# A change to a kernel

A Trainium2 kernel in raw Bass. Each change is traced through the code before it is run; then its result is given, and at the end why.

## The inputs

From the reference program:

~~~python
D_MODEL = 2048
BATCH = 1
SEQ = 512
DEPTH = 2
N_MIXERS = 2
N_A_LAYERS = (DEPTH + 1) // 2
N_B_LAYERS = DEPTH // 2
EPS = 1e-6
EXPAND = 2
CHUNK = 128
A_WIDTH = EXPAND * D_MODEL
A_GROUPS = 16
A_GROUP_DIM = A_WIDTH // A_GROUPS
B_HEAD_DIM = 128
B_HEADS = D_MODEL // B_HEAD_DIM
B_WIDTH = B_HEADS * B_HEAD_DIM
Q_BLOCK = 128
FORGET_BIAS_MEAN = 3.0
kernel_name = "hybrid_gmlp_fox_interleaved"
_drawn_inputs = setup_inputs
def setup_inputs(seed: int = 0) -> dict:
    key = jax.random.key(seed)
    ks = jax.random.split(key, 13)
    f32 = jnp.float32
    x = jax.random.normal(ks[0], (BATCH, SEQ, D_MODEL), f32)
    a_norm_g = 1.0 + 0.05 * jax.random.normal(ks[1], (N_A_LAYERS, D_MODEL), f32)
    a_w_in = jax.random.normal(ks[2], (N_A_LAYERS, D_MODEL, 3 * A_WIDTH), f32) * D_MODEL ** -0.5
    a_v_norm_g = 1.0 + 0.05 * jax.random.normal(ks[3], (N_A_LAYERS, A_WIDTH), f32)
    a_w_s = jax.random.normal(ks[4], (N_A_LAYERS, A_GROUPS, CHUNK, CHUNK), f32) * CHUNK ** -0.5
    a_b_s = 1.0 + 0.1 * jax.random.normal(ks[5], (N_A_LAYERS, A_GROUPS, CHUNK), f32)
    a_w_out = jax.random.normal(ks[6], (N_A_LAYERS, A_WIDTH, D_MODEL), f32) * A_WIDTH ** -0.5
    b_norm_g = 1.0 + 0.05 * jax.random.normal(ks[7], (N_B_LAYERS, D_MODEL), f32)
    b_w_in = jax.random.normal(ks[8], (N_B_LAYERS, D_MODEL, 4 * B_WIDTH + B_HEADS), f32) * D_MODEL ** -0.5
    b_f_bias = FORGET_BIAS_MEAN + 0.5 * jax.random.normal(ks[9], (N_B_LAYERS, B_HEADS), f32)
    b_q_norm_g = 1.0 + 0.05 * jax.random.normal(ks[10], (N_B_LAYERS, B_HEAD_DIM), f32)
    b_k_norm_g = 1.0 + 0.05 * jax.random.normal(ks[11], (N_B_LAYERS, B_HEAD_DIM), f32)
    b_w_out = jax.random.normal(ks[12], (N_B_LAYERS, B_WIDTH, D_MODEL), f32) * B_WIDTH ** -0.5
    return {"x": x, "a_norm_g": a_norm_g, "a_w_in": a_w_in, "a_v_norm_g": a_v_norm_g,
            "a_w_s": a_w_s, "a_b_s": a_b_s, "a_w_out": a_w_out,
            "b_norm_g": b_norm_g, "b_w_in": b_w_in, "b_f_bias": b_f_bias,
            "b_q_norm_g": b_q_norm_g, "b_k_norm_g": b_k_norm_g, "b_w_out": b_w_out}
def setup_inputs(seed=0):
    import zlib
    import numpy as np
    out = dict(_drawn_inputs(seed))
    spreads = {}
    factors = {'a_v_norm_g': 4.413, 'b_norm_g': 3.763, 'b_q_norm_g': 7.548, 'b_k_norm_g': 8.0}
    for name, (base, spread) in spreads.items():
        noise = np.random.default_rng([zlib.crc32(name.encode()), seed]).standard_normal(out[name].shape)
        drawn = base * np.exp(spread * noise) if base else spread * noise
        out[name] = __import__('jax').numpy.asarray(drawn.astype(out[name].dtype))
    for name, factor in factors.items():
        out[name] = (out[name] * factor).astype(out[name].dtype)
    return out
~~~

## The kernel

This version passes the check below. Parts that the changes do not touch are left out, as marked.

~~~python
from contextlib import ExitStack
import concourse.bass as bass
from concourse import mybir
F32 = mybir.dt.float32
F32R = mybir.dt.float32r
BF16 = mybir.dt.bfloat16
ACT = mybir.ActivationFunctionType
ALU = mybir.AluOpType
AX = mybir.AxisListType
ds = bass.ds
P = 128
EPS = 1e-6
def build_trunk(nc, x, a_norm_g, a_w_in, a_v_norm_g, a_w_s, a_b_s, a_w_out,
                b_norm_g, b_w_in, b_f_bias, b_q_norm_g, b_k_norm_g, b_w_out, out):
    SEQ, D = x.shape[1], x.shape[2]
    NT = SEQ // P
# ... lines 17 to 22 left out
    FB = 512
    HF = SEQ // 2
    NF = D // FB
    KP = KC // 2
    KY = AW // P
    VU = AW // (2 * FB)
    ZU = AW // FB
    NU = VU + ZU
# ... lines 31 to 35 left out
    STEPS = NU * 2 * KP
    B0 = NF * KY
    UB = NU
    KIND = ["qk", "vz", "qk", "vz", "qk", "vz", "vz", "qk"]
# ... lines 40 to 42 left out
    NB_U = len(KIND)
    NUT = UB + NB_U
    HG = 4
# ... lines 46 to 66 left out
    with ExitStack() as ctx:
        base = (nc.sbuf_base + 31) // 32 * 32
        def at(name, offset, shape, dt=F32):
            return nc.alloc_sbuf_tensor_at(name, shape, dt, offset=base + offset)
# ... lines 71 to 78 left out
        raw = at("raw", 114688, [P, 4, 4, FB])
# ... lines 80 to 83 left out
        eU = at("eU", 188416, [P, 2, FB])
        cA = at("cA", 192512, [P, 2, FB])
        zs = at("zs", 180224, [P, 2, 6, HF])
        stage = at("stage", 192512, [P, 3, NT, 2 * P])
        y0 = at("y0", 196608, [P, NT, FB])
        vg_row = at("vg_row", 196608, [P, 2, FB])
        junk_v = at("junk_v", 200704, [P, FB])
        ws_raw = at("ws_raw", 202752, [P, 4, P])
        t2 = at("t2", 204800, [P, 2, FB])
        yhl = at("yhl", 0, [P, KY - 4, 2, SEQ], F32R)
        ytail = at("ytail", 180224, [P, 4, 2, SEQ], F32R)
        w_raw = at("w_raw", 114688, [P, R, FB])
        w_hi = at("w_hi", 147456, [P, R, FB], F32R)
        w_lo = at("w_lo", 163840, [P, R, FB], F32R)
        acc = [at(f"acc{f}", (122880, 131072, 139264, 196608)[f], [P, NT, FB]) for f in range(NF)]
        junk_b = at("junk_b", 192512, [P, 2, FB])
# ... lines 100 to 105 stand in the diff
        f_rows = at("f_rows", 196608, [P, 4, SEQ])
        wf_0, wf_1 = (wf_raw[:, :].rearrange("p (k e h) -> p k e h", e=2, h=H)[:, :, e:e + 1, :] for e in range(2))
        wf_parts = [(wf_0, 1.0), (wf_1, 1.0), (wf_0, -1.0), (wf_sum[:, :, :, :], 1.0)]
        rstd_row, f_lin, f_min, f_abs = (f_rows[0:H, i, :] for i in range(4))
        f_log, f_one, cum_T = rstd_row, f_lin, f_abs
        qkT = at("qkT", 0, [P, HG, 2, SEQ])
        qkT_12 = at("qkT_12", 147456, [P, 2, 2, SEQ])
        qkT_14 = at("qkT_14", 163840, [P, 2, 2, SEQ])
        vz = at("vz", 16384, [P, 2, 2, NT, 2 * HD])
        NBK = NT * (NT + 1) // 2
        probs = at("probs", 32768, [P, 2, NBK * P])
        probs_T = at("probs_T", 43008, [P, 2, NBK * P])
        y_s = at("y_s", 53248, [P, 3, 2, SEQ], F32R)
        y_s3 = at("y_s3", 122880, [P, 2, SEQ], F32R)
        accb = [at(f"accb{f}", (65536, 90112, 74752, 99328)[f], [P, NT, FB]) for f in range(NF)]
        cum_row = at("cum_row", 196608, [P, 2, SEQ])
# ... lines 122 to 152 left out
        hrstd = small("hrstd", [P, NT])
# ... lines 154 to 167 left out
        ps = [ctx.enter_context(nc.psum_tensor(f"ps{i}", [P, 4, 512], F32)) for i in range(2)]
        pP, pX, pY, pR = ps[0][:, 0:2, :], ps[0][:, 2:4, :], ps[1][:, 0:2, :], ps[1][:, 2:4, :]
        pR_c = pR.rearrange("p b (c d) -> p (b c) d", d=GD)
        raw_loaded = [sem(f"raw_loaded{s}") for s in range(4)]
        rawb_loaded = [sem(f"rawb_loaded{s}") for s in range(3)]
# ... lines 173 to 176 left out
        lo1_ready = sem("lo1_ready")
# ... lines 178 to 244 left out
        lo_ready = sem("lo_ready")
# ... lines 246 to 259 left out
        qkT_psum = sem("qkT_psum")
        qkT_out = sem("qkT_out")
        qkT_stored = [sem("qkT_stored0"), sem("qkT_stored1")]
        v_b = sem("v_b")
        tanh_b = sem("tanh_b")
        z_b = sem("z_b")
# ... lines 266 to 290 left out
        lastT_ready = sem("lastT_ready")
        attended = sem("attended")
        yb_ready = sem("yb_ready")
        yT_psum = sem("yT_psum")
        yh_ready = sem("yh_ready")
        yl_ready = sem("yl_ready")
        tile2_used = sem("tile2_used")
        half_done = sem("half_done")
        half_added = sem("half_added")
        out_stored = sem("out_stored")
        block = ctx.enter_context(nc.Block())
        def step_of(u, ph, k):
            return (u * 2 + ph) * KP + k
        def first(u):
            return u == 0 or u == UB
        def halves_before(u):
# ... lines 307 to 318 stand in the diff
            own = u >= UB and KIND[u - UB] == "vz"
            return [(e1v if own else e1, c11_ready, 0, 1), (cA, c21_ready, 2, 1),
                    (eU, c12_ready, 0, 0), (e57v if own else e57, c22_ready, 2, 0)]
        buffers = products_of(0)
        def turns_before(u):
            return 4 * sum(KIND[b] == "vz" and KIND[b - 1] == "qk" for b in range(1, u - UB))
        def stores_before(u):
            return 4 * sum(KIND[b - 1] == "vz" for b in range(1, u - UB))
        def bank_of(h):
            if h % 2 or h == 0:
                pair, n = pR, (h + 1) // 2
            else:
                pair, n = pY, h // 2 - 1
            return pair[:, n % 2, :], pair[:, 1 - n % 2, :]
        def before(h):
            return h - 2 if h >= 3 else h - 1 if h == 1 else None
# ... lines 335 to 344 left out
        def _(sp):
            def load_x(n):
                c = n % KP
                if 3 <= n:
                    sp.wait_ge(x_turned, min(n - 2, KP))
                if n >= KP:
                    sp.wait_ge(sq_ready, (n - KP + 1) * NT)
                sp.dma_start(stage[:, n % 3, :, :], x_t[:, :, c * 2 * P:(c + 1) * 2 * P]).then_inc(x_loaded[n % 3], 16)
            def weights(u, row):
                if u < VU:
                    return a_v[row:row + P, u, :, :]
                if u < NU:
                    return a_uz[row:row + P, :, (u - VU) * FB:(u - VU + 1) * FB]
                g0, g1 = HALVES[u - UB]
                c = (0 if KIND[u - UB] == "qk" else 2 * D) + g0 * FB
                apart = D + (g1 - g0) * FB
                o = max(0, c + 2 * apart - 4 * D)
                return b_w_in[0][row:row + P, c - o:c - o + 2 * apart].rearrange("r (s c) -> r s c", s=2)[:, :, o:o + FB]
            def load_step(u, ph, k):
# ... lines 364 to 370 stand in the diff
                    sp.wait_ge(x_turned, KP + 2 * f + 2)
                    sp.wait_ge(sqb_ready, NT * (f + 1))
                elif g >= 4:
                    sp.wait_ge(lo1_ready, g - 3)
                k1, k2 = weights(u, 2 * k * P), weights(u, (2 * k + 1) * P)
                if ph == 0:
                    sp.dma_start(slot[:, 1:3, :], k1).then_inc(loaded, 16)
                    if first(u):
                        sp.dma_start(slot[:, 0, :], k2[:, 0, :]).then_inc(loaded, 16)
                    else:
                        sp.dma_start(slot[:, 0:4:3, :], k2).then_inc(loaded, 16)
                else:
                    q = u * KP + k
                    sp.dma_start(slot[:, 0:4:3, :], k2).then_inc(loaded, 16)
                    sp.wait_ge(t2_stored[q % 2], (q // 2 + 1) * 16)
                    sp.dma_start(slot[:, 2, :], t2_dram[k, :, :]).then_inc(loaded, 16)
            def load_y(k):
                if k < 2:
                    sp.wait_ge(t2_stored[k], VU * KP * 8 + ZU * KP * 8)
                    if k == 0:
                        for s in range(2):
                            sp.wait_ge(yA_stored[s], (ZU - 2) * 16)
                else:
                    sp.wait_ge(yAl_ready, k - 1)
                if k == KY - 8:
                    for s in range(2):
                        sp.wait_ge(yA_stored[s], (ZU - 1) * 16)
                sp.dma_start(t2[:, k % 2, :], yT_dram[k, :, :]).then_inc(y_loaded[k % 2], 16)
            def load(i):
                f, k = i // KY, K_ORDER[i // KY][i % KY]
                if i >= R:
                    sp.wait_ge(lo_ready, i - R + 1)
                sp.dma_start(w_raw[:, i % R, :], a_out[k * P:(k + 1) * P, f * FB:(f + 1) * FB])\
                    .then_inc(w_loaded[i % R], 16)
            def load2(i):
                p, f, k = i // (2 * NF), i // 2 % NF, i % 2
                row = (2 * p + k) * HD
                if i >= R:
                    sp.wait_ge(lo_ready, B0 + i - R + 1)
                sp.dma_start(w2_raw[:, i % R, :], b_out[row:row + HD, f * FB:(f + 1) * FB])\
                    .then_inc(w_loaded[i % R], 16)
            def load_acc(f):
                sp.wait_ge(step_done, step_of(NUT - 1, 1, f // 2 * 3 + 3))
                sp.dma_start(accb[f][:, :, :], x2_dram[f, :, :, :]).then_inc(accb_loaded[f], 16)
# ... lines 415 to 433 left out
            sp.wait_ge(lo1_ready, STEPS - 3)
# ... lines 435 to 437 left out
            for i in range(R, B0):
                f, k = i // KY, i % KY
                load(i)
                if f == 0 and k + 3 < KY - 4:
                    load_y(k + 3)
                if f == 0 and 12 <= k < 24:
                    if k == 12:
                        sp.wait_ge(lo1_ready, STEPS)
                    t, c = (k - 12) % NT, (k - 12) // NT
                    sp.dma_start(acc[c][:, t, :], x_t[:, t, c * FB:(c + 1) * FB]).then_inc(acc_loaded, 16)
                elif f == 1 and k < NT:
                    if k == 0:
                        sp.wait_ge(yA_psum, 2 * ZU)
                    sp.dma_start(acc[3][:, k, :], x_t[:, k, 3 * FB:4 * FB]).then_inc(acc3_loaded, 16)
                elif f == NF - 1 and k in (24, 26, 28):
                    load_step(UB, 0, (k - 24) // 2)
            for u in range(UB, NUT):
                for ph in range(2):
                    for k in range(KP):
                        if step_of(u, ph, k) >= STEPS + 3:
                            load_step(u, ph, k)
            sp.wait_ge(lo1_ready, STEPS + NB_U * 2 * KP - 2)
            for i in range(R):
                load2(i)
            load_acc(0)
            load_acc(1)
            for i in range(R, 2 * NF * NP):
                load2(i)
                if i == R or i == R + 2:
                    load_acc(2 + (i - R) // 2)
            for f in range(NF):
                for th in range(2):
                    sp.wait_ge(half_added, (NP - 1) * 2 * NF + 2 * f + th + 1)
                    sp.dma_start(out_t[:, 2 * th:2 * th + 2, f * FB:(f + 1) * FB],
                                 accb[f][:, 2 * th:2 * th + 2, :]).then_inc(out_stored, 16)
            sp.wait_ge(out_stored, 16 * 2 * NF)
        @block.gpsimd
        def _(pool):
            pool.memset(ident[:, :], 0.0).then_inc(const_ready, 1)
            pool.memset(ident_b[:, :], 0.0).then_inc(const_ready, 1)
            pool.memset(mask_b[:, :], 0.0).then_inc(const_ready, 1)
# ... lines 479 to 489 left out
            for i in range(VU):
# ... lines 491 to 501 left out
                for b, (buf, done, t0, n1) in enumerate(buffers):
                    g0 = i * 4 + n1 * 2
                    pool.wait_ge(v_gained, 4 * i + b + 1)
                    for t in range(2):
                        pool.dma_start(v_dram[g0:g0 + 2, :, t0 + t, :].rearrange("g p d -> p g d"),
                                       buf[:, t, :].rearrange("p (g d) -> p g d", g=2)).then_inc(v_stored, 16)
# ... lines 508 to 520 left out
            for j in range(ZU):
# ... lines 522 to 525 left out
                for e, buf in enumerate((cA, eU)):
                    pool.dma_start(buf[:, :, :].rearrange("p s (c d) -> p (s c d)", d=GD),
                                   v_dram[2 * j + e, :, :, :].rearrange("p c d -> p (c d)")).then_inc(v_loaded[e], 16)
                if j < ZU - 1:
                    for e, buf in enumerate((cA, y0[:, 0:2, :])):
                        pool.wait_ge(yA_out, 2 * j + e + 1)
                        pool.dma_start(yT_dram[4 * j + 2 * e:4 * j + 2 * e + 2, :, :].rearrange("k p t -> p k t"),
                                       buf if e else buf[:, :, :]).then_inc(yA_stored[e], 16)
# ... lines 534 to 563 left out
            def first_loads(i):
                if i == 0:
                    for s in range(2):
                        pool.wait_ge(qkT_stored[s], 16 * (H - HG))
# ... lines 568 to 572 left out
                elif i == 6:
                    pool.wait_ge(cum_stored, 16)
                    pool.wait_ge(own_stored, 16 * stores_before(NUT))
                    load_cum(0)
                    load_cum(1)
            def store_products(u):
                if u == NUT - 2:
                    pool.wait_ge(vz_stored, 16 * stores_before(u + 1))
                    pool.wait_ge(own_stored, 16 * stores_before(u + 1))
                (gv, gz), n = HALVES[u - UB], stores_before(u + 1) // 2
                z0, z1, v0, v1 = products_of(u)
                pieces = [(v0, 0, v_b, 1), (v1, 0, v_b, 2), (v1, 1, v_b, 2), (z0, 0, z_b, 1), (z0, 1, z_b, 2),
                          (v0, 1, v_b, 2), (z1, 0, z_b, 2), (z1, 1, z_b, 2)]
                for i, ((buf, _, t0, _), t, ready, count) in enumerate(pieces):
                    pool.wait_ge(ready, n + count)
                    if u + 2 < NUT:
                        pool.wait_ge(step_done, step_of(u + 1, 0, 0) + i + 2)
                    else:
# ... lines 591 to 596 stand in the diff
                    if u == NUT - 2:
                        first_loads(i)
            for u in range(UB + 1, NUT):
                b = u - UB
                if KIND[b - 1] == "vz":
                    store_products(u - 1)
                elif KIND[b] == "vz":
                    qk_power(turns_before(u) // 4)
                    for r in range(HG):
                        h = turns_before(u) + r
                        pool.wait_ge(qkT_out, h + 1)
                        for n, g in enumerate(HALVES[b - 1]):
                            pool.dma_start(qkT_dram[HG * g + r, :, n, :], stg[:, r % 2, n, :])\
                                .then_inc(qkT_stored[r % 2], 16)
                if b == 2:
                    pool.wait_ge(cumT_ready, 1)
                    pool.dma_start(cum_dram, cum_T).then_inc(cum_stored, 16)
            pool.wait_ge(step_done, step_of(NUT - 1, 1, 2))
            load_qkT(2)
            pool.wait_ge(step_done, step_of(NUT - 1, 1, 3))
            load_qkT(3)
            pool.wait_ge(step_done, step_of(NUT - 1, 1, 4))
            load_vz(1)
            pool.wait_ge(vz_stored, 16 * stores_before(NUT))
# ... lines 621 to 633 left out
        def _(act):
# ... lines 635 to 639 left out
            def high(u, ph, k):
                g, n = step_of(u, ph, k), width_of(u, ph)
                act.wait_ge(t_ready, g + 1)
                if g == STEPS:
                    act.wait_ge(step_done, STEPS)
                elif g == STEPS + 1:
                    act.wait_ge(tile_used, B0)
# ... lines 647 to 657 left out
            def x_leave(k):
# ... lines 659 to 662 left out
                if k == KP:
                    act.wait_ge(tile_used, B0 - KY + 4)
                c, gain = k % KP, a_gain if k < KP else b_gain
                turned = pX if KP <= k < 2 * KP - 2 else pR
                for e in range(2):
                    ins = act.activation(zs[:, k % 2, 2 + e:5 + e:2, :],
                                         turned[:, e, :].rearrange("p (h t) -> p h t", h=2),
                                         ACT.Copy, scale=gain[:, 2 * c + e:2 * c + e + 1])
                ins.then_inc(z_ready, 1)
            def x_high1(k):
                c = k % KP
                act.wait_ge(z_ready, k + 1)
                if k >= KP:
                    act.wait_ge(tile_used, B0 - KY + 10 + 2 * c + 1)
# ... lines 677 to 680 left out
            def x_high2(k):
# ... lines 682 to 684 left out
                if k >= KP:
                    act.wait_ge(tile_used, B0)
# ... lines 687 to 693 left out
                    act.wait_ge(x1_ready, KP)
                    act.wait_ge(s4_ready, KP)
                else:
                    act.wait_ge(sq_ready, i * NT)
                for t in range(NT):
                    act.activation(junk_x[:, t, :], stage[:, n % 3, t, :], ACT.Square,
                                   accum_out=ssx8[:, t, c:c + 1]).then_inc(sq_ready, 1)
            def middle_leave(u):
                (p1, *_), _, _, (p57, *_) = products_of(u)
                act.wait_ge(m1_done, u + 1)
                if first(u):
                    act.wait_ge(x1_ready, KP if u == 0 else 2 * KP)
                    act.wait_ge(s4_ready, KP if u == 0 else 2 * KP)
                elif u <= VU:
                    act.wait_ge(v_stored, u * 128)
                elif u < NU:
# ... lines 710 to 715 stand in the diff
                    act.wait_ge(own_stored, 16 * stores_before(u + 1))
                    act.wait_ge(cum_stored, 16)
                act.activation(p1[:, :, :], pP, ACT.Copy).then_inc(e1_ready, 1)
                act.wait_ge(m7_done, u + 1)
                act.activation(p57[:, :, :], pX, ACT.Copy).then_inc(e7_ready, 1)
            def end_leave(u):
                act.wait_ge(m6_done, u + 1)
                if u == 0:
                    act.wait_ge(sq_ready, KP * NT)
                if u > UB:
                    act.wait_ge(qkT_psum, turns_before(u + 1))
                    if stores_before(u + 1):
                        act.wait_ge(vz_stored, 16 * stores_before(u + 1))
                act.activation(eU[:, :, :], pP, ACT.Copy).then_inc(eU_ready, 1)
            def v_gate(i, b):
                buf, done, t0, n1 = buffers[b]
# ... lines 732 to 734 left out
                for t in range(2):
                    act.activation(buf[:, t, :], buf[:, t, :], ACT.Gelu_apprx_tanh,
                                   scale=rstd_a[:, t0 + t:t0 + t + 1]).then_inc(v_gelu, 1)
                for t in range(2):
# ... lines 739 to 741 left out
                    act.activation(junk_v[:, :], buf[:, t, :], ACT.Square,
                                   accum_out=vsq[:, t0 + t, 2 * i + n1:2 * i + n1 + 1]).then_inc(vsq_ready, 1)
            def z_gate(j, h):
                z, z_done, t0, _ = buffers[h]
# ... lines 746 to 754 left out
                for t in range(2):
                    ins = act.activation(y0[:, t0 + t, :], z[:, t, :], ACT.Tanh, scale=hrstd_a[:, t0 + t:t0 + t + 1])
                ins.then_inc(tanh_ready, 1)
                act.wait_ge(m_done, VU + j + 1)
                for t in range(2):
                    ins = act.activation(m[:, t, :], m[:, t, :], ACT.Gelu_apprx_tanh,
                                         scale=rstd_a[:, t0 + t:t0 + t + 1])
                ins.then_inc(gelu_ready, 1)
            def v_scale(j, e):
                buf = (cA, eU)[e]
# ... lines 765 to 767 left out
                m = buf[:, :, :].rearrange("p s (c d) -> p (s c) d", d=GD)
                for c in range(NT):
                    ins = act.activation(m[:, c, :], m[:, c, :], ACT.Copy, scale=vrstd[:, c:c + 1])
                ins.then_inc(v_scaled, 1)
# ... lines 772 to 774 left out
            def y_high(k):
                act.wait_ge(y_loaded[k % 2], (k // 2 + 1) * 16)
                if k == 0:
                    act.wait_ge(step_done, STEPS - KP)
                elif k == KC:
                    act.wait_ge(step_done, STEPS)
# ... lines 781 to 843 left out
            def x_square_b(f, t):
# ... lines 845 to 849 left out
                if n == 0:
                    act.wait_ge(tile_used, B0 - KY + 4)
# ... lines 852 to 855 left out
            act.wait_ge(step_done, STEPS - 1)
# ... lines 857 to 860 left out
            for f in range(NF):
                for k in range(KY):
                    if f * KY + k + LEAD < B0:
# ... lines 864 to 895 left out
                elif k < 7:
                    x_square_b(NF - 1, k - 3)
            middle_leave(UB)
            x_high2(KP + 1)
            x_high2(KP + 2)
            for k in range(1, KP):
                high(UB, 1, k)
                if k + 2 < KP:
                    x_high2(KP + k + 2)
            def qk_square(n, u, i):
                buf, done, t0, _ = products_of(u)[i]
                c = 4 * n + QK_ORDER.index(i)
                act.wait_ge(done, u + 1)
                if c == 0:
                    act.wait_ge(rstd_ready, 1)
                if c >= 2:
# ... lines 912 to 919 stand in the diff
                for t in range(2):
                    ins = act.activation(stg[:, c % 2, t, :], buf[:, t, :], ACT.Square,
                                         scale=rstd[:, t0 + t, :])
                ins.then_inc(qk_squares, 1)
            def qk_turned(h):
                act.wait_ge(qkT_psum, h + 1)
                if h % HG < 2:
                    act.wait_ge(qkss_ready, h // HG * 4 + 4)
                if h >= 2:
                    act.wait_ge(qkT_stored[h % 2], 32 * (h // 2))
                if h == 0:
                    act.wait_ge(gain_ready, 1)
                act.activation(stg[:, h % 2, 0, :], pR[:, 0, :], ACT.Copy)
                act.activation(stg[:, h % 2, 1, :], pR[:, 1, :], ACT.Copy, scale=gk_col).then_inc(qkT_out, 1)
            def v_scale_b(u, i):
                buf, done, t0, _ = products_of(u)[2 + i]
                act.wait_ge(done, u + 1)
                for t in range(2):
                    ins = act.activation(buf[:, t, :], buf[:, t, :], ACT.Copy, scale=rstd[:, t0 + t, :])
                ins.then_inc(v_b, 1)
            def z_tanh(u, i):
                buf, done, t0, _ = products_of(u)[i]
                n = stores_before(u + 1) // 4
                act.wait_ge(done, u + 1)
# ... lines 944 to 954 stand in the diff
                    act.wait_ge(consts_loaded, 112)
                elif n == 3:
                    act.wait_ge(wf_sum_low, 1)
                w, sign = wf_parts[n]
                act.activation(wf_hl[:, n, :, 0:2 * H].rearrange("p k (d h) -> p k d h", d=2),
                               w.broadcast_to([P, KP, 2, H]), ACT.Copy, scale=sign).then_inc(wf_hi_ready, 1)
            def forget_exp():
                act.wait_ge(f_step, 4)
                act.activation(f_abs, f_lin, ACT.Abs, bias=fb_col[0:H, :]).then_inc(f_act, 1)
                act.wait_ge(f_act, 1)
                act.activation(f_abs, f_abs, ACT.Exp, scale=-1.0).then_inc(f_act, 1)
            def forget_log():
                act.wait_ge(f_act, 2)
                act.activation(f_abs, f_abs, ACT.Ln, bias=1.0).then_inc(f_act, 1)
            def exps(h):
                s = side_of(h)
                for n, i in enumerate(Q_ROWS[0:3]):
                    p = probs[:, s, row_at[i]:row_at[i] + (i + 1) * P]
                    act.wait_ge(logits, 3 * h + n + 1)
                    act.activation(p, p, ACT.Exp, scale=-1.0, bias=nmin[:, s, i:i + 1],
                                   accum_out=rsum[:, s, i:i + 1]).then_inc(probs_ready, 1)
            def last_exp(h):
# ... lines 977 to 979 left out
                act.activation(p, p, ACT.Exp, scale=-1.0, bias=nmin[:, s, 1:2],
                               accum_out=rsum[:, s, 1:2]).then_inc(last_probs, 1)
            def probs_turned(h):
                one, two = bank_of(h)
                act.wait_ge(probsT_psum, h + 1)
                for b, bank in enumerate((one, two)):
                    ins = act.activation(probs_T[:, side_of(h), b * 4 * P:(b + 1) * 4 * P], bank, ACT.Copy)
                ins.then_inc(probsT_ready, 1)
# ... lines 988 to 998 left out
            for u in range(UB + 1, NUT):
                b = u - UB
                turns = KIND[b] == "vz" and KIND[b - 1] == "qk"
                for ph in range(2):
                    for k in range(KP):
                        high(u, ph, k)
                        if ph == 0:
                            store_t2(u, k)
                            if k == 0:
                                end_leave(u - 1)
                                if u - 1 > UB and KIND[b - 2] == "qk" and KIND[b - 1] == "vz":
                                    qk_turned(turns_before(u) - 1)
# ... lines 1011 to 1018 left out
                            elif k <= 4:
                                if b == 3 and k == 1:
                                    forget_log()
                                qk_square(turns_before(u) // 4, u - 1, QK_ORDER[k - 1])
                        else:
                            if k == 0:
                                middle_leave(u)
                            if turns and 5 <= k:
                                qk_turned(turns_before(u) + k - 5)
# ... lines 1028 to 1031 left out
                            if u == NUT - 1:
# ... lines 1033 to 1047 left out
            def split2(i):
                act.wait_ge(w_loaded[i % R], (B0 + i) // R * 16 + 16)
                if i >= R:
                    act.wait_ge(tile2_used, i - R + 1)
                elif i == 0:
                    act.wait_ge(step_done, step_of(NUT - 1, 1, KP - 1))
                act.activation(w2_hi[:, i % R, :], w2_raw[:, i % R, :], ACT.Copy).then_inc(hi_ready, 1)
            def own_turned(r):
                h = H - HG + r
                act.wait_ge(qkT_psum, h + 1)
                act.activation(qkT_of(h)[:, 0, :], pX[:, 0, :], ACT.Copy)
                act.activation(qkT_of(h)[:, 1, :], pX[:, 1, :], ACT.Copy, scale=gk_col).then_inc(qkT_out, 1)
# ... lines 1060 to 1062 left out
            end_leave(NUT - 1)
            split2(2)
            split2(3)
            for p in range(1, NP + 1):
                e, o, m = 2 * p, 2 * p + 1, 2 * NF * (p - 1)
                for i in range(2 * NF):
# ... lines 1069 to 1078 left out
                    if p == 1 and 2 <= i < 6:
                        qk_square(NP // 2 - 1, NUT - 1, QK_ORDER[i - 2])
# ... lines 1081 to 1094 left out
        def _(pe):
# ... lines 1096 to 1107 left out
            def wait_pR(u):
# ... lines 1109 to 1114 left out
                elif u > UB and turns_before(u) > turns_before(u - 1):
                    pe.wait_ge(qkT_out, turns_before(u))
                else:
                    pe.wait_ge(c11_ready, u)
            def first_half(u, k):
                g, one, end = step_of(u, 0, k), k == 0, k == KP - 1
                pe.wait_ge(lo1_ready, g + 1)
# ... lines 1122 to 1155 left out
            def second_half(u, k):
                last = u == NUT - 1
                g, one, end = step_of(u, 1, k), k == 0, k == KP - 1
                pe.wait_ge(lo1_ready, g + 1)
# ... lines 1160 to 1248 left out
            def tile(i, S, hi, lo, start, stop):
                s = i % R
                pe.wait_ge(lo_ready, i + 1)
# ... lines 1252 to 1296 left out
            def turn_head(h, u, dst):
# ... lines 1298 to 1303 left out
                mm.then_inc(qkT_psum, 1)
# ... lines 1305 to 1329 left out
            def score(h):
# ... lines 1331 to 1335 left out
                if h == 0:
                    pe.wait_ge(c11_ready, NUT)
                elif h == 2:
                    pe.wait_ge(c12_ready, NUT)
# ... lines 1340 to 1417 left out
            for u in range(UB + 1, NUT):
# ... lines 1419 to 1421 left out
                for k in range(KP):
                    second_half(u, k)
                    if KIND[b] == "vz" and KIND[b - 1] == "qk" and 3 <= k < 7:
                        h = turns_before(u) + k - 3
# ... lines 1426 to 1436 left out
            def half_block(p, f, th):
                m = (p * NF + f) * 2 + th
                if m == 0:
                    pe.wait_ge(eU_ready, NUT)
                elif m == 1:
                    pe.wait_ge(c21_ready, NUT)
# ... lines 1443 to 1447 left out
                for k in range(2):
                    n = (p * NF + f) * 2 + k
                    pe.wait_ge(lo_ready, B0 + n + 1)
# ... lines 1451 to 1483 left out
            for p in range(1, NP + 1):
                for i in range(2 * NF):
                    if p < NP:
                        heads(p, i - (p == 1))
                    if i == 0 and 3 <= p < 7:
# ... lines 1489 to 1491 left out
                        turn_head(h, NUT - 1, pX)
                    half_block(p - 1, i // 2, i % 2)
        @block.vector
        def _(dve):
            def sums(u, ph, k):
                g = step_of(u, ph, k)
                m = raw_of(g)
                dve.wait_ge(*raw_wait(g))
                if ph == 0:
                    dve.tensor_tensor(m[:, 0:2, :], m[:, 0:2, :], m[:, 1:3, :], ALU.add).then_inc(t_ready, 1)
                else:
                    dve.tensor_tensor(m[:, 1, :], m[:, 3, :], m[:, 2, :], ALU.add).then_inc(t_ready, 1)
            def sum_t2(u, k):
                g, q = step_of(u, 0, k), u * KP + k
# ... lines 1506 to 1508 left out
                dve.tensor_tensor(t2[:, q % 2, :], raw_of(g)[:, 0, :], raw_of(g)[:, 2, :], ALU.add)\
                    .then_inc(t2_ready, 1)
            def low_halves(u):
                g = step_of(u, 0, 0)
                for i, (done, count) in enumerate(((hi1_half, halves_before(u) + 1), (hi1_ready, g + 1))):
                    r = slice(2 * i, 2 * i + 2)
                    dve.wait_ge(done, count)
                    ins = dve.tensor_tensor(u_lo[:, u_of(g), r, :], raw_of(g)[:, r, :],
                                            u_hi[:, u_of(g), r, :].bitcast(F32), ALU.subtract)
                ins.then_inc(lo1_ready, 1)
            def low(u, ph, k):
                g, n = step_of(u, ph, k), width_of(u, ph)
                dve.wait_ge(hi1_ready, g + 1)
                dve.tensor_tensor(u_lo[:, u_of(g), 0:n, :], raw_of(g)[:, 0:n, :],
                                  u_hi[:, u_of(g), 0:n, :].bitcast(F32), ALU.subtract).then_inc(lo1_ready, 1)
            def x_sums(k):
# ... lines 1525 to 1529 left out
                dve.scalar_tensor_tensor(z2[:, c, 0, :], z[:, 0, :], -1.0, z[:, 5, :], ALU.mult, ALU.subtract)\
                    .then_inc(s2_ready, 1)
                dve.wait_ge(s2_ready, k + 1)
                dve.scalar_tensor_tensor(z2[:, c, 1, :], z[:, 3, :], -1.0, z2[:, c, 0, :], ALU.mult, ALU.subtract)\
                    .then_inc(s4_ready, 1)
                dve.wait_ge(x1h_ready, k + 1)
                if k >= KP:
                    dve.wait_ge(tile_used, B0 - KY + 12 + 2 * min(c, KP - 3))
# ... lines 1538 to 1546 left out
            def x_stats_a():
                dve.wait_ge(sq_ready, KP * NT)
                dve.tensor_reduce(msx_a[:, 0, :], ssx8[:, :, :], AX.X, ALU.add).then_inc(means_ready, 1)
                dve.wait_ge(means_ready, 1)
                dve.tensor_scalar(msx_a[:, 1, :], msx_a[:, 0, :], 1.0 / D, EPS, ALU.mult, ALU.add)\
                    .then_inc(means_ready, 1)
                dve.wait_ge(rstda_ready, 1)
                dve.tensor_scalar(hrstd_a[:, :], rstd_a[:, :], 0.5, None, ALU.mult).then_inc(hrstda_ready, 1)
            def sum_57(u):
                e = products_of(u)[3][0]
                dve.wait_ge(e7_ready, u + 1)
                if first(u):
                    dve.wait_ge(step_done, step_of(u, 1, 0))
                else:
                    dve.wait_ge(m5_done, u if u < UB else u - 1)
                dve.tensor_tensor(e[:, :, :], e[:, :, :], pY, ALU.add).then_inc(e57_ready, 1)
            def sum_11(u):
                e = products_of(u)[0][0]
                dve.wait_ge(e1_ready, u + 1)
                dve.wait_ge(step_done, step_of(u + 1, 0, 0) if first(u) else step_of(u, 1, 0))
                dve.tensor_tensor(e[:, :, :], e[:, :, :], pR, ALU.add).then_inc(c11_ready, 1)
            def sums_end(u):
# ... lines 1569 to 1577 left out
                dve.tensor_tensor(cA[:, :, :], eU[:, :, :], pX, ALU.add).then_inc(c21_ready, 1)
                dve.wait_ge(e57_ready, u + 1)
                dve.scalar_tensor_tensor(e[:, :, :], e[:, :, :], -1.0, eU[:, :, :], ALU.mult, ALU.subtract)\
# ... lines 1581 to 1583 left out
                else:
                    dve.wait_ge(step_done, step_of(u + 1, 0, 0))
                dve.scalar_tensor_tensor(eU[:, :, :], eU[:, :, :], -1.0, pY, ALU.mult, ALU.subtract)\
                    .then_inc(c12_ready, 1)
            def v_gain(i, b):
                buf, _, t0, n1 = buffers[b]
                dve.wait_ge(vg_loaded, i * 16 + 16)
                dve.wait_ge(vsq_ready, (4 * i + b + 1) * 2)
                dve.tensor_tensor(buf[:, :, :], buf[:, :, :], vg_row[:, n1:n1 + 1, :].broadcast_to([P, 2, FB]), ALU.mult)\
                    .then_inc(v_gained, 1)
            def v_stats():
                dve.tensor_reduce(vms[:, 0, :], vsq[:, :, :], AX.X, ALU.add).then_inc(means_ready, 1)
                dve.wait_ge(means_ready, 3)
                dve.tensor_scalar(vms[:, 1, :], vms[:, 0, :], 1.0 / AW, EPS, ALU.mult, ALU.add).then_inc(means_ready, 1)
            def z_silu(j, h):
                t0 = 2 * h
                dve.wait_ge(tanh_ready, 2 * j + h + 1)
                dve.scalar_tensor_tensor(y0[:, t0:t0 + 2, :], y0[:, t0:t0 + 2, :], 1.0, buffers[h][0][:, :, :],
                                         ALU.add, ALU.mult).then_inc(silu_ready, 1)
            def z_times_u(j, h):
                t0 = 2 * h
                dve.wait_ge(silu_ready, 2 * j + h + 1)
                dve.wait_ge(gelu_ready, 2 * j + h + 1)
                for t in range(2):
                    ins = dve.scalar_tensor_tensor(y0[:, t0 + t, :], y0[:, t0 + t, :], hrstd_a[:, t0 + t:t0 + t + 1],
                                                   buffers[2 + h][0][:, t, :], ALU.mult, ALU.mult)
                if h == 1:
                    ins.then_inc(y0_ready, 1)
            def mix_leave(j, e):
# ... lines 1613 to 1617 left out
                dve.scalar_tensor_tensor(m, pR_c, bs_col[:, g:g + 1], m, ALU.add, ALU.mult).then_inc(y_ready, 1)
# ... lines 1619 to 1696 left out
            def split(i):
                dve.wait_ge(hi_ready, i + 1)
                dve.tensor_tensor(w_lo[:, i % R, :], w_raw[:, i % R, :], w_hi[:, i % R, :].bitcast(F32),
                                  ALU.subtract).then_inc(lo_ready, 1)
            def add_out(f):
# ... lines 1702 to 1706 left out
                for b in range(2):
                    o = acc[f][:, 2 * b:2 * b + 2, :]
                    ins = dve.tensor_tensor(o, ps[f % 2][:, 2 * b:2 * b + 2, :], o, ALU.add)
                    if f == NF - 1:
                        ins.then_inc(sum3_out, 1)
                if f < NF - 1:
                    ins.then_inc(sum_out, 1)
            def x_means():
                dve.wait_ge(sqb_ready, NF * NT)
                dve.tensor_reduce(msx[:, 0, :], ssx[:, :, :], AX.X, ALU.add).then_inc(means_ready, 1)
                dve.wait_ge(means_ready, 5)
                dve.tensor_scalar(msx[:, 1, :], msx[:, 0, :], 1.0 / D, EPS, ALU.mult, ALU.add).then_inc(means_ready, 1)
                dve.wait_ge(consts_loaded, 96)
                dve.scalar_tensor_tensor(gk_col, qg_col, -SCALE, kg_col, ALU.mult, ALU.mult).then_inc(gain_ready, 1)
            dve.wait_ge(step_done, STEPS - 1)
# ... lines 1722 to 1724 left out
            for f in range(NF):
                for k in range(KY):
                    if f * KY + k + LEAD < B0:
# ... lines 1728 to 1767 left out
            for k in range(KP):
# ... lines 1769 to 1780 left out
                elif k == 6:
                    dve.wait_ge(rstd_ready, 1)
                    dve.tensor_scalar(hrstd[:, :], rstd[:, :, 0], 0.5, None, ALU.mult).then_inc(hrstd_ready, 1)
            sum_t2(UB + 1, 0)
            def qk_sum(n, u, i):
                c = 4 * n + QK_ORDER.index(i)
                dve.wait_ge(qk_squares, c + 1)
                dve.tensor_reduce(qkss[:, i, :, :],
                                  stg[:, c % 2, :, :].rearrange("p t (h d) -> p t h d", d=HD), AX.X, ALU.add)\
                    .then_inc(qkss_ready, 1)
            def qk_mean(n, i):
                dve.wait_ge(qkss_ready, 4 * n + QK_ORDER.index(i) + 1)
                dve.tensor_scalar(qkms[:, i, :], qkss[:, i, :, :].rearrange("p t h -> p (t h)"), 1.0 / HD, EPS,
                                  ALU.mult, ALU.add).then_inc(qkms_ready, 1)
            def qk_norm(n, u, i):
                buf, _, t0, _ = products_of(u)[i]
                c = 4 * n + QK_ORDER.index(i) + 1
                dve.wait_ge(qkr_ready, c)
                r = qkr[:, i, :, :, 0]
                dve.tensor_tensor(r, r, rstd[:, t0:t0 + 2, :].broadcast_to([P, 2, HG]), ALU.mult).then_inc(qkr_scaled, 1)
                dve.wait_ge(qkr_scaled, c)
                m = buf[:, :, :].rearrange("p t (h d) -> p (t h) d", d=HD)
                for t in range(2):
                    ins = dve.tensor_tensor(m[:, t * HG:(t + 1) * HG, :], m[:, t * HG:(t + 1) * HG, :],
                                            qkr[:, i, t, :, :].broadcast_to([P, HG, HD]), ALU.mult)
                ins.then_inc(qk_normed, 1)
            def z_half(u, i):
# ... lines 1808 to 1814 stand in the diff
                dve.tensor_tensor(wf_sum[:, :, :, :], wf_0, wf_1, ALU.add).then_inc(wf_sum_low, 1)
            def wf_low(n):
                w, sign = wf_parts[n]
                dve.wait_ge(wf_hi_ready, n + 1)
                if n == 3:
                    dve.wait_ge(wf_sum_low, 1)
                dve.scalar_tensor_tensor(wf_hl[:, n, :, 2 * H:3 * H], w[:, :, 0, :], sign,
                                         wf_hl[:, n, :, 0:H].bitcast(F32), ALU.mult, ALU.subtract).then_inc(wf_sum_low, 1)
            def forget_rows():
                dve.wait_ge(own_stored, 64)
                dve.wait_ge(rstdT_psum, 1)
                dve.tensor_copy(rstd_row, pR[0:H, 1, :]).then_inc(f_step, 1)
            def forget_leave():
                dve.wait_ge(f_psum, 1)
                dve.wait_ge(f_step, 1)
                dve.tensor_copy(f_abs, pR[2 * H:3 * H, 0, :]).then_inc(f_step, 1)
                dve.wait_ge(f_step, 2)
                dve.tensor_tensor(f_lin, pR[0:H, 0, :], f_abs, ALU.add).then_inc(f_step, 1)
                dve.wait_ge(f_step, 3)
                dve.tensor_tensor(f_lin, f_lin, rstd_row, ALU.mult).then_inc(f_step, 1)
                dve.wait_ge(f_step, 4)
                dve.tensor_scalar(f_min, f_lin, fb_col[0:H, :], 0.0, ALU.add, ALU.min).then_inc(f_step, 1)
            def forget_sums():
# ... lines 1838 to 1842 left out
                dve.tensor_tensor_scan(cum_T, f_one, f_log, 0.0, ALU.mult, ALU.add).then_inc(cumT_ready, 1)
            def row_logits(h):
# ... lines 1845 to 1847 left out
                for n, i, bank, c in ((1, 3, one, 0), (2, 2, two, 0), (2, 0, two, 3 * P)):
                    w = (i + 1) * P
                    dve.wait_ge(scores, 2 * h + n)
                    dve.tensor_tensor_reduce(out=probs[:, s, row_at[i]:row_at[i] + w], in0=bank[:, c:c + w],
                                             in1=cum_row[:, h % 2, 0:w], scale=1.0, scalar=3e38, op0=ALU.add,
                                             op1=ALU.min, accum_out=nmin[:, s, i:i + 1]).then_inc(logits, 1)
            def last_row_logits(h):
# ... lines 1855 to 1857 left out
                dve.tensor_tensor_reduce(out=probs[:, s, row_at[1]:row_at[1] + 2 * P], in0=one[:, 0:2 * P],
                                         in1=cum_row[:, h % 2, 0:2 * P], scale=1.0, scalar=3e38, op0=ALU.add,
                                         op1=ALU.min, accum_out=nmin[:, s, 1:2]).then_inc(last_logits, 1)
            def row_scales(h):
# ... lines 1862 to 1866 left out
                dve.tensor_tensor(rinv[:, s, :], rinv[:, s, :], hrstd[:, :], ALU.mult).then_inc(rinv_ready, 1)
            def gate_head(h):
# ... lines 1869 to 1874 left out
                for t in range(NT):
                    ins = dve.scalar_tensor_tensor(yb[:, e, t, :], two[:, t * P:(t + 1) * P], rinv[:, s, t:t + 1],
                                                   vz[:, p % 2, 1, t, e * HD:(e + 1) * HD], ALU.mult, ALU.mult)
                ins.then_inc(yb_ready, 1)
# ... lines 1879 to 1883 left out
            for u in range(UB + 1, NUT):
                b = u - UB
                n = turns_before(u) // HG
# ... lines 1887 to 1913 left out
                for k in range(KP):
                    if k + 1 < KP:
                        sums(u, 1, k + 1)
                    elif u + 1 < NUT:
                        sums(u + 1, 0, 0)
                    if u == NUT - 1:
# ... lines 1920 to 1926 left out
                    if k == KP - 1 and u + 1 < NUT:
# ... lines 1928 to 1932 left out
                    elif k == 1 and u < NUT - 1:
# ... lines 1934 to 1944 left out
                    elif u == NUT - 1:
# ... lines 1946 to 1958 left out
            def split2(i):
                dve.wait_ge(hi_ready, B0 + i + 1)
                dve.tensor_tensor(w2_lo[:, i % R, :], w2_raw[:, i % R, :], w2_hi[:, i % R, :].bitcast(F32),
                                  ALU.subtract).then_inc(lo_ready, 1)
            def add_half(m):
# ... lines 1964 to 1971 left out
                dve.tensor_tensor(o, (pP, pX)[th], o, ALU.add).then_inc(half_added, 1)
# ... lines 1973 to 1975 left out
            sums_end(NUT - 1)
            split2(2)
            split2(3)
            for p in range(1, NP + 1):
                e, o, m = 2 * p, 2 * p + 1, 2 * NF * (p - 1)
                for i in range(2 * NF):
# ... lines 1982 to 1991 left out
                    if p == 1:
                        if 3 <= i < 7:
                            qk_sum(NP // 2 - 1, NUT - 1, QK_ORDER[i - 3])
                            qk_mean(NP // 2 - 1, QK_ORDER[i - 3])
                    elif p == 2:
                        if i in (2, 3, 6, 7):
                            qk_norm(NP // 2 - 1, NUT - 1, QK_ORDER[(i - 2) % 4 if i < 4 else i - 4])
# ... lines 1999 to 2029 left out
~~~

## The check

Each version is built for the chip and then run in the instruction-level simulator with its race detector on. The run must end, and the outputs must be finite and agree with the reference within bounds. A version can fail by a data race, a semaphore race, a deadlock, NaN or inf, wrong values, a read of memory that it has not written, or a refusal by the build. The simulator fills memory that was never written with NaN and refuses most reads of bytes that still belong to an earlier tile. The race detector takes semaphore waits and drains, with what follows from them, as order. Queue order serves between TensorE's matmuls and transposes, except in the row-tile case below; on another engine it does not order a compute instruction's write after an earlier compute instruction's read, whatever the distance. It also counts as data races, when nothing orders them, two engines on one PSUM bank and 32-partition quadrant, reads included; two matmuls from different row tiles of one tiling mode into one bank and quadrant; and two Pool instructions in which different Q7 cores both read or both write the same 16 partitions, the cores being counted from each operand's start partition. A wait on an engine's compute instruction covers its earlier compute instructions. Most reads of SBUF or PSUM bytes last written under another tensor's name are refused, padding included.

## Change 1, to the kernel above

~~~diff
--- before.py
+++ after.py
@@ -100,6 +100,7 @@
         e1v = at("e1v", 196608, [P, 2, FB])
         e57v = at("e57v", 200704, [P, 2, FB])
         stg = at("stg", 114688, [P, 2, 2, FB])
+        z_t = at("z_t", 180224, [P, 2, 2, FB])
         wf_raw = at("wf_raw", 114688, [P, KC * H])
         wf_sum = at("wf_sum", 115712, [P, KP, 1, H])
         wf_hl = at("wf_hl", 116224, [P, 4, KP, 3 * H], F32R)
@@ -307,12 +308,31 @@
             return u - 1 if u <= UB else u - 2
         def width_of(u, ph):
             return 4 if first(u) == (ph == 1) else 3
+        slot_of, use_of, user_of = {}, {}, {}
+        last_use, uses = {}, [0] * 4
+        for g in range(NUT * 2 * KP):
+            if g < STEPS:
+                pick = g % 4
+            elif g < STEPS + 3:
+                pick = g - STEPS + 1
+            else:
+                fourth = g < step_of(UB + 1, 0, 0) or step_of(UB + 4, 0, 4) <= g < step_of(UB + 5, 0, 0) or \
+                    g >= step_of(UB + 6, 0, 4)
+                pick = min(range(0 if fourth else 1, 4),
+                           key=lambda n: last_use[n] if n or last_use[0] >= STEPS else STEPS - 1)
+            slot_of[g], user_of[g] = pick, last_use.get(pick)
+            last_use[pick] = g
+            uses[pick] += 1
+            use_of[g] = uses[pick]
         def raw_of(g):
-            return raw[:, g % 4, :, :] if g < STEPS else raw[:, 1 + (g - STEPS) % 3, :, :]
+            return raw[:, slot_of[g], :, :]
         def raw_wait(g):
-            if g < STEPS:
-                return raw_loaded[g % 4], (g // 4 + 1) * 32
-            return rawb_loaded[(g - STEPS) % 3], ((g - STEPS) // 3 + 1) * 32
+            n = slot_of[g]
+            if g < STEPS or n == 0:
+                return raw_loaded[n], use_of[g] * 32
+            return rawb_loaded[n - 1], (use_of[g] - STEPS // 4) * 32
+        def fourth_done(u):
+            return max(g for g in slot_of if slot_of[g] == 0 and g < step_of(u, 0, 0)) + 1
         def u_of(g):
             return g % 2 if g < STEPS else (g + 1) % 2
         def products_of(u):
@@ -364,7 +384,13 @@
                 g = step_of(u, ph, k)
                 slot, loaded = raw_of(g), raw_wait(g)[0]
                 if g >= STEPS + 3:
-                    sp.wait_ge(lo1_ready, g - 2)
+                    if slot_of[g] == 0 and user_of[g] < STEPS:
+                        sp.wait_ge(lo_ready, B0)
+                    else:
+                        sp.wait_ge(lo1_ready, user_of[g] + 1)
+                    if slot_of[g] == 0 and turns_before(u):
+                        for n in range(2):
+                            sp.wait_ge(qkT_stored[n], 32 * (turns_before(u) // 2))
                 elif g >= STEPS:
                     f = g - STEPS
                     sp.wait_ge(x2_stored[f], 16)
@@ -591,6 +617,8 @@
                         pool.wait_ge(step_done, step_of(u + 1, 0, min(i + 2, KP - 1)))
                     if u == UB + 1 and i == 4:
                         pool.wait_ge(consts_loaded, 96)
+                        for n in range(2):
+                            pool.wait_ge(qkT_stored[n], 32 * (turns_before(u + 1) // 2))
                         pool.dma_start(wf_raw[:, :], wf_dram).then_inc(consts_loaded, 16)
                     pool.dma_start(vz_dram[int(ready is z_b), gz if ready is z_b else gv, :, t0 + t, :], buf[:, t, :])\
                         .then_inc(own_stored if 0 < i < 5 else vz_stored, 16)
@@ -710,6 +738,7 @@
                     act.wait_ge(y0_ready, u - VU)
                 elif KIND[u - UB] == "qk":
                     act.wait_ge(qkT_psum, turns_before(u))
+                    act.wait_ge(z_b, stores_before(u + 1) // 2)
                 elif u == UB + 1:
                     act.wait_ge(x2_stored[NF - 1], 16)
                 else:
@@ -912,8 +941,8 @@
                     act.wait_ge(qkss_ready, c - 1)
                 if c == 4:
                     act.wait_ge(f_psum, 1)
-                elif c > 4 and c % 4 < 2:
-                    act.wait_ge(z_b, stores_before(u + 1) // 2)
+                elif n != 1 and c % 4 < 2:
+                    act.wait_ge(lo1_ready, fourth_done(u + 1))
                 for s in range(2):
                     if c and c % 4 < 2:
                         act.wait_ge(qkT_stored[s], 32 * 2 * n)
@@ -944,11 +973,11 @@
                 if u == UB + 1:
                     act.wait_ge(hrstd_ready, 1)
                 if i == 0:
-                    for s in range(2):
-                        act.wait_ge(qkT_stored[s], 32 * (turns_before(u + 1) // 2))
-                    act.wait_ge(z_b, 2 * n)
+                    act.wait_ge(qkT_psum, turns_before(u + 1))
+                    if n:
+                        act.wait_ge(z_b, 2 * n)
                 for t in range(2):
-                    ins = act.activation(stg[:, i, t, :], buf[:, t, :], ACT.Tanh, scale=hrstd[:, t0 + t:t0 + t + 1])
+                    ins = act.activation(z_t[:, i, t, :], buf[:, t, :], ACT.Tanh, scale=hrstd[:, t0 + t:t0 + t + 1])
                 ins.then_inc(tanh_b, 1)
             def wf_high(n):
                 if n == 0:
@@ -1808,7 +1837,7 @@
                 buf = products_of(u)[i][0]
                 n = stores_before(u + 1) // 2 + i
                 dve.wait_ge(tanh_b, n + 1)
-                dve.scalar_tensor_tensor(buf[:, :, :], stg[:, i, :, :], 1.0, buf[:, :, :], ALU.add, ALU.mult)\
+                dve.scalar_tensor_tensor(buf[:, :, :], z_t[:, i, :, :], 1.0, buf[:, :, :], ALU.add, ALU.mult)\
                     .then_inc(z_b, 1)
             def wf_add():
                 dve.wait_ge(consts_loaded, 112)
~~~

### Trace

1. The diff, in order.
 - New `z_t`, 8192 bytes at 180224.
 - A table sets the raw slot of each step; `raw_of`, `raw_wait` and the new `fourth_done` use it.
 - `load_step` waits on the slot's previous user, on `lo_ready` for slot 0's first return, and on `qkT_stored`.
 - The `wf_raw` DMA gains `qkT_stored` waits.
 - `middle_leave` of a qk unit gains a `z_b` wait.
 - `qk_square` changes a `z_b` wait for `lo1_ready`.
 - `z_tanh` writes `z_t`, drops `qkT_stored`, and gains `qkT_psum`.
 - `z_half` reads `z_t`.

2. Constants: KP=8, VU=4, ZU=8, NU=UB=12, STEPS=192, NUT=20, so steps run 0..319; B0=128. A raw slot is 8192 bytes: slot 0 at 114688, slot 1 at 122880, slot 2 at 131072, slot 3 at 139264, ending at 147456. `stg` is exactly slot 0. `wf_raw`, `wf_sum` and `wf_hl` end at 122368, inside slot 0.

3. The table by hand. Steps 192, 193, 194 take slots 1, 2, 3. At 195 the key for slot 0 is 191, below 192, so slot 0 is picked. A cycle of four follows, with slot 0 at 195, 199, 203, 207. From 208 slots 1, 2, 3 cycle, so 257→2, 258→3, 259→1. `step_of(UB+4,0,4)`=260 takes 0, then 2, 3, 1, 0 and so on, with slot 0 last at 268 and 271→1. From 272 the cycle is 2, 3, 1, giving 289→1, 290→2, 291→3. `step_of(UB+6,0,4)`=292 takes 0, then slot = (g-292)%4. The last steps are 316→0, 317→1, 318→2, 319→3. The old rule `1 + (g-STEPS)%3` gave 317→3, 318→1, 319→2.

4. Semaphore thresholds. Slot 0 had 48 uses before STEPS; step 195 is use 49, threshold 1568 on `raw_loaded[0]`. Slot 1 at step 192 has `use_of`=49, threshold 32 on `rawb_loaded[0]`. Apart from steps 192 to 195, which have other waits, each reload waits for `lo1_ready` of the preceding user, so two loads of one slot are not in flight together. The counts agree.

5. Does step 195 overwrite a live `w_raw`? With a first address of 114688 and `acc0` at 122880, the ring is limited to slot 0. `sp.wait_ge(lo_ready, B0)` requires all 128 `split` subtractions. This closes it.

6. Does slot 0 overwrite `stg` during step 260 or 292? `turns_before(UB+4)`=8, so both semaphores must reach 128; two turned units give 2*4 DMAs of 16 each, which is 128. For UB+6 twelve heads give 192. The last of those stores are issued by Pool at UB+3 and UB+5, before the products of the following unit. The last head turns on ACT at k==0 of UB+4, needing only steps loaded in slots 1 to 3. Neither a race nor a cycle follows here.

7. Does `stg` overwrite a live slot 0? For n=0, `fourth_done(UB+1)`=208, the last low of step 207. For n=2 it is 269. For n=3 it is 317, the low of step 316. For n=1 slot 0 was last used at 207, and `f_psum` protects the forget weights. `qkT_stored` at 64 orders the `wf_raw` load behind the previous stores. All close.

8. `z_t` covers 180224..188416, beneath `eU` at 188416. Lines 80-83 are left out, but the gap between `raw` and `eU` and the later protections fit `e1` and `e57` there. The writer waits `qkT_psum` at `turns_before(u+1)`, 4 for UB+1, so PE has read the turned products. The next qk `middle_leave` waits `z_b`: 2 at UB+2 and 8 at UB+7, where vz units 1, 3, 5, 6 supply two each. The call to `z_half` is left out; the lines ahead of DVE's phase 1 loop have room for it. `z_t` is an ordinary SBUF operand, written in full by ACT before DVE reads it under the same name.

9. Now the consumers of the raw region after step 319. SP runs `sp.wait_ge(lo1_ready, STEPS + NB_U * 2 * KP - 2)`, which is 318, and then `load2(0..3)` into `w2_raw`. A value of 318 means the low of step 317 is complete, not those of 318 and 319. The diff does not touch this line. Under the old rule step 317 was slot 3's last user, so 318 freed slot 3 exactly. Under the new table slots 2 and 3 still hold steps 318 and 319.

10. Where is `w2_raw`? Its declaration is among lines 122-152, left out, so the printed placements must narrow it. It takes four rows of 2048 bytes, 8192 in all.
 - Below 65536: `qkT`, `vz`, `probs`, `probs_T`, `y_s` fill everything.
 - 65536 to 107520 holds the four `accb`, with gaps of at most 7168 bytes; 107520 to 114688 is 7168 too.
 - Slot 0 is `stg`, rewritten by `qk_square` at p==1 while the `load2` ring runs.
 - `y_s3` takes 122880..126976.
 - `qkT_12` takes 147456..155648 and `qkT_14` 163840..172032. The upper halves, 155648 and 172032, match `w2_hi` and `w2_lo`: `split2(0)` waits `step_of(NUT-1,1,KP-1)`=319, which frees u buffer 1, used by step 318.
 - 180224..196608 holds the last products, and `cum_row` lies at 196608.
 What remains is 126976..147456. Any 8192 bytes in it meet slot 2 or slot 3. The old wait of 318 excludes slot 2, then used by 319, and slot 1, then used by 318. Slot 3 at 139264 is the placement with which that wait was sufficient.

11. Could another wait protect step 319? `load2` for i<4 has no wait of its own, and `w_loaded` is awaited only by the reader. Before it SP only issued the loads of step 319, for which it waited on slot 3's prior user, 315, and `t2_stored`. The load of step 319 may even be in flight; the Trainium skill's DMA page says DMAs on one queue are not ordered in their writes. DVE's `sums` and `low`, and ACT's `high`, for step 319 read and write slot 3 after `lo1_ready` reaches 318. Nothing orders them before the `w2_raw` DMA.

12. Ranking. The table, counts, `stg` and `z_t` protections hold as far as printed. The unchanged tail wait of 318 no longer fits a cycle that ends on slots 2 and 3. The expected first failure is an unordered `load2` write against the raw accesses of step 319 (or 318). The reservation is the undeclared placement of `w2_raw`, which was deduced by elimination.

Verdict before the run: it fails with a data race (chance of passing: 12 in 100).

### Result

The version deadlocked.

~~~text
DeadlockException: Deadlock detected!
simulate(): machine quiescent with 41 timeline(s) still parked — deadlock:
  core 0 I-13128: parked on SemWait { wait: SyncWait { sync_type: semaphore, id: 123, ant_name: Some("eU_ready"), wait_mode: sem_ge_imm, wait_value: Some(15), wait_reg: None }, receive_overhead_ns: 29 }
  core 0 I-1314
~~~

## Trying a fix

The cut message shows one waiter needing `eU_ready` 15, the copy of `end_leave(14)`. In `store_products(13)`, `n` is `stores_before(14) // 2`, that is 0. The change's `for n in range(2)` at `i == 4` reuses that name and leaves `n` at 1. Piece 5 then waits for `v_b` 3 instead of 2. Unit 13 supplies only two; the next comes from unit 15. Pieces 5, 6 and 7 never go out, so `vz_stored` stays below the 64 that `end_leave(14)` awaits, and ACT cannot reach unit 15's `v_scale_b`. The loop needs its own name. `load_step` also loops over `n`, but has no other use of it. Separately, steps 9 to 11 found the stale 318 before `load2`; the likely placement of `w2_raw` makes it a hidden race, so it becomes 320.

~~~diff
--- before.py
+++ after.py
@@ -483,5 +483,5 @@
                         if step_of(u, ph, k) >= STEPS + 3:
                             load_step(u, ph, k)
-            sp.wait_ge(lo1_ready, STEPS + NB_U * 2 * KP - 2)
+            sp.wait_ge(lo1_ready, STEPS + NB_U * 2 * KP)
             for i in range(R):
                 load2(i)
@@ -618,6 +618,6 @@
                     if u == UB + 1 and i == 4:
                         pool.wait_ge(consts_loaded, 96)
-                        for n in range(2):
-                            pool.wait_ge(qkT_stored[n], 32 * (turns_before(u + 1) // 2))
+                        for s in range(2):
+                            pool.wait_ge(qkT_stored[s], 32 * (turns_before(u + 1) // 2))
                         pool.dma_start(wf_raw[:, :], wf_dram).then_inc(consts_loaded, 16)
                     pool.dma_start(vz_dram[int(ready is z_b), gz if ready is z_b else gv, :, t0 + t, :], buf[:, t, :])\
~~~

With `n` left at 0, pieces 5 to 7 wait for `v_b` 2 and `z_b` 2, which unit 13 supplies, so `vz_stored` reaches 64 and `end_leave(14)` runs. The tail wait of 320 covers the lows of steps 318 and 319. It would deadlock if DVE put `split2(0)` ahead of the low of step 319, which is unlikely. The main risk is another race in units 15 to 19, which the deadlock kept from running. Chance of passing: 68 in 100.

The patched version passed the check.

The run confirms that the deadlock is gone and that no second fault stops the program; the patched version was not run on a chip. The rename cures the fault. The wait of 320 had no run of its own, so it is unproven and rests on a guess at `w2_raw`'s left-out placement. It gives up any overlap of the first `load2` transfers with the lows of steps 318 and 319. Renaming the unpacked `n` would also serve.

## Why change 1 failed

A Python `for` has no scope of its own: its target rebinds a name of the enclosing function, and later trips of an outer loop read the value left behind. In the kernel before the change no loop stood there, so `n` held one value for all eight pieces.

A chip would hang too (not run): the waits are in the program, and the Trainium skill's page on debugging hangs names unsatisfiable semaphore waits as a cause.

The trace in hindsight. No step visited the scope of the new loop. Step 7 checked only that 64 orders the `wf_raw` load, and took the inserted loop as having no effect beyond waiting; its "All close" and step 12's "protections hold as far as printed" stand for the overwriting that they weigh, and do not reach the waits of pieces 5 to 7. Step 6 weighed the waits in `load_step`, whose loop variable nothing reads later; its "Neither a race nor a cycle follows here" stands for those waits, though Pool never reaches the stores at UB+3 and UB+5 that it counts on. The verdict's data race was the wrong kind of failure.

The slot numbers, thresholds and `fourth_done` values recount correctly. The second fault of steps 9 to 11 is likely real, since the failing version waits for 318 while slot 3 serves step 319, but the address of `w2_raw` is not printed and no run showed that race. Step 10's "What remains is 126976..147456" is not established either, because its elimination passed over the bytes from 200704 up. The deadlock came before that point, and the patched version already waits for 320. Step 12 ranked that possible tail race first, although Pool stops at unit 13's stores.

To carry over. When a change inserts a Python loop inside a builder function, check whether its loop variable is a name that later code or the next trip of the enclosing loop reads, and recompute what reads it, waits included, with the value left behind.
